# A change to a kernel

A Trainium2 kernel in Tile. Each change is traced through the code before it is run; then its result is given, and at the end why.

## The inputs

From the reference program:

~~~python
D_MODEL = 1024
BATCH = 1
SEQ = 512
DEPTH = 2
GRID_W = 64
Q_BLOCK = 128
N_BRANCHES = 4
BRANCH_WIDTH = 256
A_Q_HEADS = 4
A_KV_HEADS = 2
A_HEAD_DIM = 64
ROPE_THETA = 10000.0
SSM_HEADS = 4
SSM_HEAD_DIM = 64
SSM_GROUPS = 2
SSM_STATE = 128
SSM_CONV = 5
SSM_CHUNK = 128
DIFF_HEADS = 4
DIFF_QK_DIM = 32
DIFF_V_DIM = 64
REL_BUCKETS = 32
REL_MAX_DIST = 128
SGU_GROUPS = 4
SGU_GROUP_DIM = 64
SGU_CHUNK = 128
N_EXPERTS = 16
EC_CAPACITY = 2
D_FF_EXPERT = 1024
PLE_DIM = 256
EPS = 1e-6
IN_SIZES = (
    A_Q_HEADS * A_HEAD_DIM, A_KV_HEADS * A_HEAD_DIM, A_KV_HEADS * A_HEAD_DIM,
    SSM_HEADS * SSM_HEAD_DIM, SSM_HEADS * SSM_HEAD_DIM,
    SSM_GROUPS * SSM_STATE, SSM_GROUPS * SSM_STATE, SSM_HEADS, SSM_HEADS,
    DIFF_HEADS * 2 * DIFF_QK_DIM, DIFF_HEADS * 2 * DIFF_QK_DIM, DIFF_HEADS * DIFF_V_DIM,
    2 * SGU_GROUPS * SGU_GROUP_DIM,
)
IN_WIDTH = sum(IN_SIZES)
CONV_CH = SSM_HEADS * SSM_HEAD_DIM + 2 * SSM_GROUPS * SSM_STATE
HEAD_DIM = 64
BLOCK = 128
def setup_inputs(seed=0):
    out = dict(first_inputs(seed))
    for name, value in second_inputs(seed + 1).items():
        if name != "x":
            out[name + "_2"] = value
    return out
def setup_inputs(seed=0):
    import zlib
    import numpy as np
    out = dict(_drawn_inputs(seed))
    spreads = {}
    factors = {'g_qnorm': 8.0,
     'g_knorm': 8.0,
     'd_skip': 3.976,
     'g_sgu': 2.807,
     'b_spatial': 2.767,
     'g_ple': 4.825,
     'norm_g_2': 8.0,
     'b_ada_2': 6.608,
     'sinks_2': 64.0,
     'w_br_a_2': 2.898,
     'w_br_b_2': 2.775}
    for name, (base, spread) in spreads.items():
        noise = np.random.default_rng([zlib.crc32(name.encode()), seed]).standard_normal(out[name].shape)
        drawn = base * np.exp(spread * noise) if base else spread * noise
        out[name] = __import__('jax').numpy.asarray(drawn.astype(out[name].dtype))
    for name, factor in factors.items():
        out[name] = (out[name] * factor).astype(out[name].dtype)
    return out
~~~

## The kernel

This version passes the check below. Parts that the changes do not touch are left out, as marked.

~~~python
import math
from contextlib import ExitStack, nullcontext
import numpy as np
import concourse.bass as bass
import concourse.tile as tile
from concourse import mybir
from concourse._compat import with_exitstack
FT = mybir.dt.float32
FR = mybir.dt.float32r
AF = mybir.ActivationFunctionType
OP = mybir.AluOpType
AX = mybir.AxisListType
S = 512
D = 1024
KT = 8
NB = 4
P = 128
EPS = 1e-6
NEG = -1e30
GONE = -3e38
# ... lines 21 to 37 left out
def consts():
# ... lines 39 to 63 left out
    r2 = np.stack([np.cos(ang), np.sin(ang)]).astype(f32)
# ... lines 65 to 78 left out
class Net:
    def __init__(self, ctx, tc, ap, stop=None):
# ... lines 81 to 83 left out
        self.sb = E(tc.tile_pool(name="work", bufs=1))
        self.ps = E(tc.tile_pool(name="psum", bufs=1, space=bass.MemoryType.PSUM))
        self.dr = E(tc.tile_pool(name="dram", bufs=1, space=bass.MemoryType.DRAM))
# ... lines 87 to 94 left out
    def ae(self, name, dt=FT):
        return self.sb.tile([P, S + 4], dt, name=name, tag="ae", bufs=NA)[:, :S]
    def pt(self, name, dt=FT):
        return self.sb.tile([P, NB, S], dt, name=name, tag="pt", bufs=NP)
    def sm(self, name, n=8, p=P):
        return self.sb.tile([P, 32], FT, name=name, tag="sm", bufs=16)[:p, :n]
    def sa(self, name, n=8):
        return self.sb.tile([P, 8], FT, name=name, tag="sa", bufs=32)[:, :n]
    def mm(self, name):
        return self.ps.tile([P, S], FT, name=name, tag="mm", bufs=NPM)
    def at(self, name):
        return self.ps.tile([P, S], FT, name=name, tag="at", bufs=NPA)
    def lg2(self, name):
        t = self.ps.tile([P, 2, S], FT, name=name, tag="lg", bufs=NPL)
        return t[:, 0], t[:, 1]
    def act(self, out, in_, func, **kw):
        return self.nc.scalar.activation(out, in_, func, **kw)
# ... lines 112 to 119 left out
    def ts(self, out, a, s1, op0, s2=None, op1=None):
        if op1 is None:
            return self.nc.vector.tensor_scalar(out, a, s1, None, op0=op0)
        return self.nc.vector.tensor_scalar(out, a, s1, s2, op0=op0, op1=op1)
    def stt(self, out, a, s, b, op0, op1):
        return self.nc.vector.scalar_tensor_tensor(out, a, s, b, op0=op0, op1=op1)
    def mat(self, out, lhsT, rhs, start=True, stop=True, **kw):
        return self.nc.tensor.matmul(out, lhsT, rhs, start=start, stop=stop, **kw)
# ... lines 128 to 138 left out
        raw = self.sb.tile([P, 2048], FT, name="wst", tag="wst", bufs=NW)
# ... lines 140 to 148 left out
        h = self.sb.tile([P, 1024], FR, name="wh", tag="wh", bufs=2)
# ... lines 150 to 160 left out
    def mm3(self, out, wh, wl, xh, xl, first, last, wstat=True):
# ... lines 162 to 170 left out
        return self.tc.high_priority(offset=n) if n else nullcontext()
    def proj_fm(self, w, c0, c1, xh, xl, evac, kn=KT, rope=False, early=0, pre=()):
# ... lines 173 to 215 left out
    def split(self, out_h, out_l, src, scale=None):
        if scale is None:
            self.act(out_h, src, AF.Copy)
            self.tt(out_l, src, out_h.bitcast(FT), OP.subtract)
        else:
            self.act(out_h, src, AF.Copy, scale=scale)
            self.stt(out_l, src, scale, out_h.bitcast(FT), OP.mult, OP.subtract)
# ... lines 223 to 226 left out
    def rows(self, r, width=None):
        rb = self.at("rb")
        for tb in range(NB):
            if width is None:
                l = r[:, tb:tb + 1].to_broadcast([P, P])
            else:
                l = width(tb)
            self.mat(rb[:, tb * P:tb * P + P], l, self.ident)
        return rb
    def mean_sq(self, gains=(None,), on=None):
        acc, last = [None] * len(gains), []
        pool = self.tr if len(gains) == 1 else self.ae
        for kt in range(KT):
            for i, g in enumerate(gains):
                sq = pool("sq")
                if g is None:
                    self.act(sq, self.x[kt], AF.Square)
                else:
                    self.act(sq, self.x[kt], AF.Square, scale=g[:, kt:kt + 1])
                if kt == KT - 1:
                    last.append(sq)
                elif acc[i] is None:
                    acc[i] = sq
                else:
                    nx = pool("sqa")
                    (on or self.nc.vector).tensor_tensor(nx, acc[i], sq, op=OP.add)
                    acc[i] = nx
        ps = self.at("ms")
# ... lines 255 to 260 left out
    def rms_cols(self, on=None):
        ms = self.sm("msb", NB)
        self.ts(ms, self.mean_sq(on=on)[0], EPS, OP.add)
        return self.inv_rms(ms, NB)
    def rms_rows(self):
        return self.rows(self.rms_cols())
    def norm(self, g, shift=None, before=None):
        nc = self.nc
        if before is None:
            rb = self.rms_rows()
        else:
            m1, m2 = self.mean_sq((None, before))
            t = self.sm("msb", NB)
            self.ts(t, m1, EPS, OP.add)
# ... lines 275 to 278 left out
            self.ts(t, t, EPS, OP.add)
            self.tt(r12, r1, self.inv_rms(t, NB), OP.mult)
            rb = self.rows(r12)
# ... lines 282 to 285 left out
        xh = self.sb.tile([P, KT, S], FR, name="xh", tag="xh", bufs=1)
        xl = self.sb.tile([P, KT, S], FR, name="xl", tag="xl", bufs=1)
        for kt in range(KT):
            y = self.tr("xn")
            self.stt(y, self.x[kt], g[:, kt:kt + 1], rb, OP.mult, OP.mult)
            if shift is None:
                self.split(xh[:, kt], xl[:, kt], y)
            else:
                self.act(xh[:, kt], y, AF.Identity, bias=shift[:, kt:kt + 1])
                self.stt(xl[:, kt], y, shift[:, kt:kt + 1], xh[:, kt].bitcast(FT), OP.add, OP.subtract)
        return [xh[:, kt] for kt in range(KT)], [xl[:, kt] for kt in range(KT)]
    def norm_raw(self, g):
        xh = self.sb.tile([P, KT, S], FR, name="xh", tag="xh", bufs=1)
        xl = self.sb.tile([P, KT, S], FR, name="xl", tag="xl", bufs=1)
        for kt in range(KT):
            self.act(xh[:, kt], self.x[kt], AF.Copy, scale=g[:, kt:kt + 1])
            self.stt(xl[:, kt], self.x[kt], g[:, kt:kt + 1], xh[:, kt].bitcast(FT), OP.mult, OP.subtract)
        return [xh[:, kt] for kt in range(KT)], [xl[:, kt] for kt in range(KT)]
    def factors(self, on=None):
# ... lines 305 to 307 left out
        self.rb = self.fm("rbs")
        self.copy(self.rb, self.rows(r))
    def fmul(self, out, ps, scale=None, m=P):
        if scale is None:
            self.tt(out[:m], ps[:m], self.rb[:m], OP.mult)
        else:
            self.stt(out[:m], ps[:m], scale, self.rb[:m], OP.mult, OP.mult)
    def tmul(self, out, ps, tb):
        self.flip ^= 1
        if self.flip:
            self.act(out, ps, AF.Copy, scale=self.rt[:, tb:tb + 1])
        else:
            self.ts(out, ps, self.rt[:, tb:tb + 1], OP.mult)
    def setup(self):
        nc, ap = self.nc, self.ap
        self.ident = self.const("ident", [P, P], ap["c_ident"])
        xin = [self.pt("xin%d" % i).rearrange("p a b -> p (a b)").rearrange("p (a b) -> p a b", a=2) for i in range(2)]
        for tb in range(NB):
# ... lines 326 to 358 left out
        for gi, grp in enumerate(groups):
# ... lines 360 to 370 left out
            for name, _ in grp:
# ... lines 372 to 376 left out
        ps = self.mm("vps")
# ... lines 378 to 382 left out
    def t5_bias(self):
        nc, ap = self.nc, self.ap
        t5 = self.pt("t5").rearrange("p a b -> p (a b)")
        nc.scalar.dma_start(t5[:32, :1024], ap["c_t5"])
        rb = self.sm("relb", 4)
        nc.scalar.dma_start(rb[:32], ap["rel_bias"])
        bv = t5[:, 1024:]
        for hf in range(2):
            ps = self.at("t5p")
            self.mat(ps[:4], rb[:32], t5[:32, hf * S:hf * S + S])
            self.act(bv[:4, hf * S:hf * S + S], ps[:4], AF.Copy, scale=math.sqrt(32.0))
        self.t5d = self.dr.tile([4, 1024], FT, name="t5d")
        nc.scalar.dma_start(self.t5d, bv[:4, :1024])
    def phase(self, parts):
        t = self.sb.tile([P, 1792], FT, name="pc", tag="pc", bufs=1)
        out, c = [], 0
        for name, n in parts:
# ... lines 400 to 402 left out
            out.append(v)
# ... lines 404 to 406 left out
        for kt in range(KT):
            self.nc.sync.dma_start(self.xd[kt], self.x[kt])
        self.x = None
    def unpark(self):
        self.x = []
        for kt in range(KT):
            t = self.fm("x%d" % kt)
            self.nc.sync.dma_start(t, self.xd[kt])
            self.x.append(t)
# ... lines 416 to 420 left out
    def branch_out(self, name):
        return [(self.fm(name + "h", FR), self.fm(name + "l", FR)) for _ in range(2)]
    def sgu(self, l, xh, xl, w_in, vv):
        nc, ap = self.nc, self.ap
        u = []
        def ev(i, m, ps):
# ... lines 427 to 429 left out
            u.append(t)
# ... lines 431 to 434 left out
        ws = self.ae("wsp")
        nc.scalar.dma_start(ws.rearrange("p (g s) -> p g s", g=4), ap["w_spatial"][l].rearrange("g t s -> t g s"))
# ... lines 437 to 441 left out
        ps = self.at("wsps")
        for g in range(4):
            self.tp(ps[:, g * P:g * P + P], ws[:, g * P:g * P + P])
        self.copy(wt, ps)
        ms = self.sm("msv", NB)
        for tb in range(NB):
# ... lines 448 to 451 left out
        for tb in range(NB):
            v = vv[tb]
            self.stt(v, v, r[:, tb:tb + 1], gr[:, :256], OP.mult, OP.mult)
        outs = self.branch_out("od")
        for t in range(2):
            ps = self.at("sv")
# ... lines 458 to 468 left out
            self.split(outs[t][0], outs[t][1], y2)
        return outs
    def probs(self, e, s, dst, qb, nk):
        p = self.ae("pn")
        self.ts(p[:, :nk * P], e[:, :nk * P], s, OP.mult)
        self.put_t(p, dst, qb, range(nk))
    def put_t(self, p, dst, qb, kts, off=0):
        kts = list(kts)
        ps = self.at("tp")
        for i, kt in enumerate(kts):
            self.tp(ps[:, i * P:i * P + P], p[:, (kt - off) * P:(kt - off) * P + P])
        self.copy(dst[:, kts[0]:kts[0] + len(kts), qb * P:qb * P + P],
                  ps[:, :len(kts) * P].rearrange("p (k n) -> p k n", k=len(kts)))
    def gqa(self, l, qkv, av):
# ... lines 483 to 493 left out
        for j in range(2):
            for sw in range(2):
# ... lines 496 to 499 left out
                tabs.append(tv)
        rs_ = []
        for tb in range(NB):
            sq = self.ae("sqq")
            self.act(sq[:, :384], qkv[tb][:, :384], AF.Square)
            ms, m2 = self.sm("msq", 6), self.sm("msq2", 6)
            nc.vector.tensor_reduce(ms, sq[:, :384].rearrange("p (h d) -> p h d", h=6), axis=AX.X, op=OP.add)
            self.ts(m2, ms, 1.0 / 64, OP.mult, EPS, OP.add)
            rs_.append(self.inv_rms(m2, 6))
        qkT = [self.fm("qkT%d" % i) for i in range(4)]
        for tb in range(NB):
# ... lines 511 to 539 left out
        outs = self.branch_out("oa")
        for kv in range(2):
            pts = [self.pt("pta%d" % j) for j in range(2)]
            for qb in range(NB):
                es = []
                mx, nm, ss, rs = (self.sa(n, 2) for n in ("mx", "nm", "ss", "rs"))
                lg = self.lg2("lg")
                with self.ahead(60):
                    for j in range(2):
                        self.mat(lg[j], qkT[kv][j * 64:j * 64 + 64, qb * P:qb * P + P], qkT[2 + kv][j * 64:j * 64 + 64, :])
                for j in range(2):
                    nc.vector.tensor_reduce(mx[:, j:j + 1], lg[j], axis=AX.X, op=OP.max)
                self.ts(nm, mx, -0.125, OP.mult)
                for j in range(2):
                    e = self.ae("e")
                    self.act(e, lg[j], AF.Exp, scale=0.125, bias=nm[:, j:j + 1], accum_out=ss[:, j:j + 1])
                    es.append(e)
                nc.vector.reciprocal(rs, ss)
                for j in range(2):
                    self.probs(es[j], rs[:, j:j + 1], pts[j], qb, NB)
            ps = self.at("av")
            for kt in range(NB):
                for j in range(2):
                    self.mat(ps[j * 64:j * 64 + 64], av[:, kt * P + kv * 64:kt * P + kv * 64 + 64], pts[j][:, kt], start=kt == 0, stop=kt == NB - 1)
            self.split(outs[kv][0], outs[kv][1], ps)
        return outs
    def diff_pre(self, l, xh, xl, w_in):
        nc = self.nc
        qd = self.dr.tile([4, 2, P, S], FT, name="qd%d" % l)
        def ev(i, m, ps):
            y, h, l_ = self.tr("cqk"), self.tr("cqkh", FR), self.tr("cqkl", FR)
            self.fmul(y, ps)
            self.split(h, l_, y)
            nc.sync.dma_start(qd[i, 0], h.bitcast(FT))
            nc.sync.dma_start(qd[i, 1], l_.bitcast(FT))
        def stacked(t, j):
            w = self.sb.tile([P, 2048], FR, name="qks", tag="wst", bufs=NW)[:96].rearrange("p (o m n) -> p o m n", o=2, m=2)
            for o_, i, order in ((0, t, (0, 0, 1)), (1, 2 + t, (0, 1, 0))):
                for k, part in enumerate(order):
                    nc.gpsimd.dma_start(w[k * 32:k * 32 + 32, o_], qd[i, part, j * 64:j * 64 + 64].rearrange("(m d) n -> d m n", m=2))
            return w
        o = OFF1[9]
        self.proj_fm(w_in, o, o + 512, xh, xl, ev)
        return stacked
    def diff(self, l, cv, stacked):
# ... lines 585 to 587 left out
        for j, n in enumerate(("lambda_q1", "lambda_k1", "lambda_q2", "lambda_k2")):
            nc.scalar.dma_start(lt[:, j * 32:j * 32 + 32], ap[n][l:l + 1].to_broadcast([P, 32]))
        lp, le, nl = self.sm("lp", 2), self.sm("le", 2), self.sm("nl", 1)
        for j in range(2):
            nc.vector.tensor_tensor_reduce(lt[:, 128 + j * 32:160 + j * 32], lt[:, j * 64:j * 64 + 32], lt[:, j * 64 + 32:j * 64 + 64],
                                           1.0, 0.0, OP.mult, OP.add, lp[:, j:j + 1])
        self.act(le, lp, AF.Exp)
        self.stt(nl, le[:, 1:2], -lam_init, le[:, 0:1], OP.add, OP.subtract)
        gd = self.sm("gd", 1)
        for j in range(2):
            nc.scalar.dma_start(gd[j * 64:j * 64 + 64], ap["g_diff"][l].rearrange("(a b) -> a b", b=1))
# ... lines 599 to 645 stand in the diff
            self.ts(ms, ps[:, :8], EPS, OP.add)
            r = self.inv_rms(ms, 8)
# ... lines 648 to 658 stand in the diff
        self.nc.sync.dma_start(w, w_in[:, o:o + 8].rearrange("(k p) n -> p k n", p=P))
        wz = self.ae("dtz")[:, :256].rearrange("p (k n) -> p k n", k=KT)
        self.nc.gpsimd.memset(wz, 0.0)
        g = self.vec["g_mix"][:, l * 8:l * 8 + 8]
        self.tt(wz[:, :, :8], w, g[:, :, None].to_broadcast([P, KT, 8]), OP.mult)
        ps = self.at("dtp")
        for kt in range(KT):
            q = kt % 4 * 32
            self.mat(ps[q:q + 32], wz[:, kt], self.x[kt], start=kt < 4, stop=kt >= 4)
        v = self.ae("dtv")
        self.act(v, ps, AF.Copy)
        return v
    def ssm(self, l, xh, xl, w_in, dtv, ahead):
# ... lines 672 to 675 left out
        self.ts(hw, cw, 0.5, OP.mult)
        hb = self.sm("hb", 6)
        self.ts(hb, cb, 0.5, OP.mult)
        al, ae = self.sm("al", 8), self.sm("ae", 8)
        nc.scalar.dma_start(al[:, 0:4], ap["a_log_f"][l:l + 1].to_broadcast([P, 4]))
        nc.scalar.dma_start(al[:, 4:8], ap["a_log_b"][l:l + 1].to_broadcast([P, 4]))
        self.act(ae, al, AF.Exp)
# ... lines 683 to 686 left out
        pt = self.at("dtt")
        for tb in range(NB):
            self.mat(pt[:, tb * 8:tb * 8 + 8], dtv[:, tb * P:tb * P + P], self.sel16[:, :8])
# ... lines 690 to 694 left out
        self.tt(vv, pt[:, :32].rearrange("p (c h) -> p c h", c=NB), self.rt[:, :, None].to_broadcast([P, NB, 8]), OP.mult)
        self.tt(vv, vv, dtb[:, None, :].to_broadcast([P, NB, 8]), OP.add)
        self.act(a, v, AF.Abs)
        self.act(e, a, AF.Exp, scale=-1.0)
        self.act(e, e, AF.Ln, bias=1.0)
        self.stt(dl, v, 0.0, e, OP.max, OP.add)
        self.stt(dav, dlv, -1.0, ae[:, None, :].to_broadcast([P, NB, 8]), OP.mult, OP.mult)
        pc = self.at("cums")
# ... lines 703 to 708 left out
        for d_ in range(2):
            self.ts(nacs.rearrange("p (c d h) -> p d c h", c=NB, d=2)[:, d_], pcv[:, d_, 0], -1.0, OP.mult)
            self.act(wend.rearrange("p (c d h) -> p d c h", c=NB, d=2)[:, d_], pcv[:, d_, 1], AF.Exp)
        self.tt(wend, wend, dl, OP.mult)
        xbc = []
        def ev_x(i, m, ps):
# ... lines 715 to 719 left out
            self.ts(y, xp[:, 0:512], hw[:, i:i + 1], OP.mult, hb[:, i:i + 1], OP.add)
            for k in range(1, 5):
                self.stt(y, xp[:, k:k + 512], hw[:, k * 6 + i:k * 6 + i + 1], y, OP.mult, OP.add)
            th = self.ae("th")
            self.act(th, y, AF.Tanh)
            self.stt(y, th, 1.0, y, OP.add, OP.mult)
            xbc.append(y)
# ... lines 727 to 729 left out
        for tb in range(NB):
# ... lines 731 to 739 left out
        outs = self.branch_out("ob")
# ... lines 741 to 744 left out
        for g in range(2):
# ... lines 746 to 752 left out
            for hh in range(2):
                h = g * 2 + hh
                parts = []
                for d_ in range(2):
# ... lines 757 to 761 left out
                    self.act(cd, pr.rearrange("p (c n) -> p c n", c=NB)[:, :, P - 1 if d_ == 0 else 0], AF.Exp)
# ... lines 763 to 765 left out
                    for c in range(NB):
                        self.act(ed[:, c * P:c * P + P], pr[:, c * P:c * P + P], AF.Exp, bias=nacs[:, c * 8 + hd:c * 8 + hd + 1])
                    edv = ed.rearrange("p (c n) -> p c n", c=NB)
                    self.tt(edv, edv, dlv[:, :, hd:hd + 1].to_broadcast([P, NB, P]), OP.mult)
                    parts.append(ed)
# ... lines 771 to 773 left out
                mts.append(mt)
# ... lines 775 to 781 left out
            self.stt(y, xbc[g], dsk[:, g:g + 1], py, OP.mult, OP.add)
            for d_ in range(2):
                order = [0, 1, 2] if d_ == 0 else [3, 2, 1]
                xw = self.ae("xw")
                st = self.ae("st")
                for k, c in enumerate(order):
# ... lines 788 to 792 left out
                for k, c in enumerate(order):
                    self.mat(ps[:, k * P:k * P + P], xb[c][:, 256 + g * P:256 + g * P + P], xw[:, k * P:k * P + P])
                for k, c in enumerate(order):
# ... lines 796 to 798 left out
                    else:
                        for hh in range(2):
                            a = (k - 1) * P + hh * 64
                            self.stt(dst[:, hh * 64:hh * 64 + 64], st[:, a:a + 64], cds[hh, d_][:, c:c + 1],
# ... lines 803 to 810 left out
                self.act(eo, pr, AF.Exp)
                po = self.at("yoff")
                for k, c in enumerate(order):
# ... lines 814 to 818 left out
            ys.append(y)
        def ev_z(i, m, ps):
# ... lines 821 to 824 left out
            self.stt(z, th, 1.0, z, OP.add, OP.mult)
# ... lines 826 to 828 left out
        s0, s1 = self.ae("s0"), self.ae("s1")
        self.act(s0, ys[0], AF.Square)
        self.act(s1, ys[1], AF.Square)
        self.tt(s0, s0, s1, OP.add)
        ps = self.at("mss")
        for tb in range(NB):
            self.mat(ps[:, tb:tb + 1], s0[:, tb * P:tb * P + P], self.inv256)
        ms = self.sm("mss2", NB)
        self.ts(ms, ps[:, :NB], EPS, OP.add)
        rb = self.rows(self.inv_rms(ms, NB))
        for t in range(2):
            y = self.ae("yb")
# ... lines 841 to 847 stand in the diff
        wt = {}
        def prep(d):
            h, l_ = (self.tr(n_, FR).rearrange("p (k n) -> p k n", k=2) for n_ in ("bh", "bl"))
            self.split(h, l_, wt["w"][:, :, d * P:d * P + 2 * P])
            wt[d] = h, l_
        def gate_evac(dt):
            def ev(i, m, ps):
                d = dt + i
                if d == 0:
                    wt["w"] = self.wtile(wb, [(0, D)], [0, 1])
                    prep(0)
                if d % 2 == 0 and d < KT - 2:
                    prep(d + 2)
# ... lines 861 to 866 stand in the diff
                for kt in range(2):
                    self.mm3(pb, bh[:, kt, c], bl[:, kt, c], outs[kt][0], outs[kt][1], kt == 0, kt == 1)
                if first:
                    self.stt(macc[d], th, 1.0, pb, OP.add, OP.mult)
                else:
# ... lines 872 to 882 stand in the diff
            h, l_ = self.fm("mh", FR), self.fm("ml", FR)
            self.split(h, l_, macc[d], scale)
            mh.append(h)
            ml.append(l_)
        self.unpark()
        if before is not None:
            rb = self.rows(self.r1)
            for kt in range(KT):
                self.stt(self.x[kt], self.x[kt], before[:, kt:kt + 1], rb, OP.mult, OP.mult)
        def ev(i, m, ps):
            if gate is None:
                self.tt(self.x[i], self.x[i], ps, OP.add)
            else:
                self.stt(self.x[i], ps, gate[:, i:i + 1], self.x[i], OP.mult, OP.add)
            if fills:
                fills.pop(0)()
        self.proj_fm(w, 0, D, mh, ml, ev)
    def mix1(self, l, fills):
        self.fills = fills
# ... lines 902 to 904 left out
        xh, xl = self.norm_raw(self.vec["g_mix"][:, l * 8:l * 8 + 8])
        self.factors()
        cv = [self.fm("cv%d" % i) for i in range(2)]
        vv = [self.fm("vv%d" % i) for i in range(2)]
        ob = self.ssm(l, xh, xl, w_in, dtv, cv + vv)
        if l == 0:
            self.t5_bias()
        def ev_cv(i, tb, ps):
            c = tb % 2 * 256
            if i:
                self.act(vv[tb // 2][:, c:c + 256], ps, AF.Gelu_apprx_tanh, scale=self.rt[:, tb:tb + 1])
            else:
                self.tmul(cv[tb // 2][:, c:c + 256], ps, tb)
        self.proj_tm(w_in, [(OFF1[11], OFF1[12]), (OFF1[12] + 256, OFF1[13])], xh, xl, ev_cv)
        cv = [cv[tb // 2][:, tb % 2 * 256:tb % 2 * 256 + 256] for tb in range(NB)]
        vv = [vv[tb // 2][:, tb % 2 * 256:tb % 2 * 256 + 256] for tb in range(NB)]
        od = self.sgu(l, xh, xl, w_in, vv)
        macc = [self.fm("macc%d" % d) for d in range(KT)]
        self.claim(*macc)
        qkv = [self.fm("qkv%d" % tb) for tb in range(NB)]
        av = self.fm("av")
        def ev_qkv(i, tb, ps):
            if i == 0:
                self.tmul(qkv[tb][:, :256], ps, tb)
            else:
                self.tmul(qkv[tb][:, 256:384], ps[:, :P], tb)
                self.tmul(av[:, tb * P:tb * P + P], ps[:, P:], tb)
        self.proj_tm(w_in, [(0, 256), (256, 512)], xh, xl, ev_qkv)
# ... lines 933 to 941 stand in the diff
        nc, ap = self.nc, self.ap
        order = [(w_[pr * 2 + j], k2) for pr in range(8)
                 for w_ in (ap["w_exp_gate"][l], ap["w_exp_up"][l], ap["w_exp_down"][l])
                 for k2 in range(4) for j in range(2)]
        ready, half = [], []
        def load():
            to = plan.pop(0) if plan else "wst"
            src, k2 = order.pop(0)
            src = src.rearrange("(c p k) n -> c p k n", p=P, k=2)[k2]
            if to in ("fm", "tr", "ae"):
                t = [getattr(self, to)("we") for _ in range(4)]
# ... lines 953 to 955 left out
                ready.append(lambda k, h: t[k * 2 + h])
            elif to == "wh":
# ... lines 958 to 960 left out
                ready.append(lambda k, h: t[k][:, h * S:h * S + S])
            else:
                if to == "pt":
                    t = self.pt("we").rearrange("p a b -> p (a b)").rearrange("p (k n) -> p k n", k=2)
                elif to == "x":
# ... lines 966 to 969 left out
                    t = half.pop(0)
                else:
                    t = self.sb.tile([P, 2048], FT, name="wst", tag="wst", bufs=NW).rearrange("p (k n) -> p k n", k=2)
                nc.sync.dma_start(t, src)
                ready.append(lambda k, h: t[:, k, h * S:h * S + S])
        def take():
            if not ready:
                load()
            return ready.pop(0)
# ... lines 979 to 984 left out
        for _ in FIRST:
            load()
        xes = [[self.fm("xe") for _ in range(4)] for _ in range(2)]
# ... lines 988 to 994 left out
        lg = self.at("rlg")
        for kt in range(KT):
            q = kt % 4 * 32
            self.mat(lg[q:q + 32], wz[:, kt], self.x[kt], start=kt < 4, stop=kt >= 4)
        rt = self.rms_cols()
        lf = self.tr("rlf")
        self.act(lf, lg, AF.Copy)
        lt = self.at("rlt")
        for tb in range(NB):
            self.mat(lt[:, tb * 16:tb * 16 + 16], lf[:, tb * P:tb * P + P], self.sel16)
        mx, sm, rs = self.sm("rmx", 4), self.sm("rsm", 4), self.sm("rrs", 4)
# ... lines 1006 to 1009 left out
        nc.vector.tensor_reduce(mx, afv, axis=AX.X, op=OP.max)
        self.tt(afv, afv, mx[:, :, None].to_broadcast([P, NB, 16]), OP.subtract)
        self.act(aff, aff, AF.Exp)
        nc.vector.tensor_reduce(sm, afv, axis=AX.X, op=OP.add)
        nc.vector.reciprocal(rs, sm)
        self.tt(afv, afv, rs[:, :, None].to_broadcast([P, NB, 16]), OP.mult)
        at = self.at("aft")
        for tb in range(NB):
# ... lines 1018 to 1027 left out
        for hf in range(2):
            for tb in range(NB):
# ... lines 1030 to 1033 left out
                self.act(y, ps, AF.Copy, scale=rt[:, tb:tb + 1])
# ... lines 1035 to 1037 left out
        for _ in range(2):
            load()
        st = self.at("slt")
        for tb in range(NB):
            self.tp(st[:, tb * 16:tb * 16 + 16], w[:16, tb * P:tb * P + P])
        ms = self.sb.tile([P, 64], FT, name="chosen", tag="chosen", bufs=1)
        self.ts(ms, st[:, :64], 0.0, OP.is_lt)
        cn = self.at("cnt")
        self.mat(cn[:, :64], self.tri[:, 0], ms, start=True, stop=False, skip_group_check=True)
        for tb in range(1, NB):
# ... lines 1048 to 1050 left out
        slot = self.sb.tile([P, 64], FT, name="slot", tag="slot", bufs=1)
        self.tt(slot, cn[:, :64], ms, OP.mult)
        oh = [self.pt("oh%d" % hx, FR) for hx in range(2)]
# ... lines 1054 to 1059 left out
        def gather(g4, d2, xs):
# ... lines 1061 to 1070 left out
            for i in range(2):
                dt = d2 * 2 + i
                o = slice(i * 256, i * 256 + 256)
                if i:
                    self.act(t[:, o], ps[:, o], AF.Copy, scale=self.gm2[:, l * 8 + dt:l * 8 + dt + 1])
                else:
                    self.ts(t[:, o], ps[:, o], self.gm2[:, l * 8 + dt:l * 8 + dt + 1], OP.mult)
            xs.append(t)
# ... lines 1079 to 1099 left out
        def step(kind):
            if kind == 0 and sc:
                sc.pop(0)()
            elif kind == 1 and ga:
                ga.pop(0)()
            elif late and pr >= 6:
                late.pop(0)()
        xs, nxt = [], []
        onehot(0)
        for pr in range(8):
# ... lines 1110 to 1114 left out
            for d2 in part:
                ga.append(lambda g4=g4, d2=d2, nx=nxt: gather(g4, d2, nx))
            xc = pr % 2 * P
            pss = []
            for _ in range(2):
                two = self.lg2("eu") if pss else [self.mm("eg%d" % i) for i in range(2)]
                for k2 in range(4):
                    ts = [take() for j in range(2)]
                    if pr == 0 and not pss:
                        gather(0, k2, xs)
                    for k in range(2):
                        kt = k2 * 2 + k
                        e = xs[kt // 2][:, kt % 2 * 256 + xc:kt % 2 * 256 + xc + P]
                        for fh in range(2):
                            for j in range(2):
                                self.mat(two[fh][j * 64:j * 64 + 64], e[:, j * 64:j * 64 + 64],
                                         ts[j](k, fh), start=kt == 0, stop=kt == KT - 1)
                    step(k2 % 2 * 2)
                pss.append(two)
            hts = []
            for fh in range(2):
# ... lines 1136 to 1141 left out
                pt = self.at("hdt")
                for k in range(4):
                    self.tp(pt[:, k * P:k * P + P], hd[:, k // 2 * 256 + k % 2:k // 2 * 256 + 256:2])
                ht = self.ae("ht")
                self.copy(ht, pt)
                hts.append(ht)
            py = [self.mm("ey%d" % i) for i in range(2)]
            for k2 in range(4):
                ts = [take() for j in range(2)]
                for k in range(2):
                    ft = k2 * 2 + k
                    for dh in range(2):
                        for j in range(2):
                            self.mat(py[dh][j * 64:j * 64 + 64], hts[ft // 4][:, ft % 4 * P + j * 64:ft % 4 * P + j * 64 + 64],
                                     ts[j](k, dh), start=ft == 0, stop=ft == KT - 1)
# ... lines 1157 to 1162 left out
            for dh in range(2):
                yh, yl = self.tr("yh", FR), self.tr("yl", FR)
                self.split(yh, yl, py[dh], tn[1])
                for d in (0, 2):
                    sc.append(lambda i=dh * 4 + d, yh=yh, yl=yl, oht=tn[0]: [scatter(i + j, yh, yl, oht) for j in range(2)])
# ... lines 1168 to 1171 left out
    def ple_pre(self, l):
# ... lines 1173 to 1175 left out
        def turn():
            for i in range(2):
                ph.append(self.fm("ph%d" % i, FR))
                pl.append(self.fm("pl%d" % i, FR))
# ... lines 1180 to 1182 left out
                self.split(ph[i], pl[i], ps)
        wt = []
        pin = [self.ae("pin") for _ in range(2)]
        for tb in range(NB):
            nc.scalar.dma_start(pin[tb // 2][:, tb % 2 * 256:tb % 2 * 256 + 256], ap["p"][l, 0, tb * P:tb * P + P])
        def part(i):
            if i == 0:
                wt.append(self.pt("wple").rearrange("p a b -> p (a b)").rearrange("p (k n) -> p k n", k=2))
                nc.sync.dma_start(wt[0], ap["w_ple"][l].rearrange("(k p) n -> p k n", p=P))
            if i % 4 == 0:
                wt.append(self.wsplit([(0, 2, 0, S, wt[0][:, :, i * P:i * P + S])], 2, S))
# ... lines 1194 to 1198 left out
            pw.append(self.fm("pw%d" % i))
            self.act(pw[-1], ps, AF.Copy, scale=0.5)
        gate = []
        def gate_w():
            t = self.pt("wpg").rearrange("p a b -> p (a b)").rearrange("p (k n) -> p k n", k=KT)
            nc.sync.dma_start(t, ap["w_ple_gate"][l].rearrange("(k p) n -> p k n", p=P)[:, :, :256])
            gate.append(t)
        def gate_split():
            t = gate.pop(0)
            for i in range(2):
                gate.append(self.wsplit([(0, KT, 0, P, t[:, :, i * P:i * P + P])], KT, P))
        return pw, gate, [turn] + [lambda i=i: part(i) for i in range(KT)] + [gate_w, gate_split]
    def ple(self, l, pw, gate):
        xh, xl = self.norm_raw(self.vec["g_ple"][:, l * 8:l * 8 + 8])
        held = []
        def ev(i, m, ps):
            held.append(ps)
            if i == 0:
                return
            if i == 1:
                self.factors()
                end(0)
            end(i)
        def end(i):
            ps = held[i]
            th = self.tr("pth")
            self.fmul(th, ps, 0.5)
            self.act(th, th, AF.Tanh)
            self.stt(th, th, 1.0, pw[i], OP.add, OP.mult)
            self.tt(self.x[i], self.x[i], th, OP.add)
# ... lines 1229 to 1233 left out
    def ada(self, l):
        nc, ap = self.nc, self.ap
        if l == 0:
            c = self.vec["c"]
            th, hc = self.sm("cth", 8), self.sm("chf", 8)
            self.act(th, c, AF.Tanh, scale=0.5)
            self.ts(hc, c, 0.5, OP.mult)
            self.cz = self.const("cz", [P, KT])
            self.stt(self.cz, th, 1.0, hc, OP.add, OP.mult)
# ... lines 1243 to 1245 left out
        def start(n):
            t = self.pt("wada").rearrange("p a b -> p (a b)").rearrange("p (k n) -> p k n", k=KT)
            nc.sync.dma_start(t, ap["w_ada_2"][l].rearrange("(k p) n -> p k n", p=P)[:, :, n * 256:n * 256 + 256])
            if n % 2 == 0:
                acc.append(self.ae("adac"))
            a = acc[-1][:, n % 2 * 256:n % 2 * 256 + 256]
            for k in range(KT):
                self.act(t[:, k], t[:, k], AF.Copy, scale=self.cz[:, k:k + 1])
# ... lines 1254 to 1256 left out
        def end():
            ps = self.at("ada")
            for j in range(24):
                self.mat(ps[:, j:j + 1], acc[j // 4][:, j % 4 * P:j % 4 * P + P], self.one)
            self.act(mod, ps[:, :24], AF.Copy)
            nc.gpsimd.tensor_tensor(mod, mod, self.vec["b_ada"][:, l * 24:l * 24 + 24], op=OP.add)
            g = self.vec["norm_g"][:, l * 8:l * 8 + 8]
            nc.gpsimd.tensor_tensor(gs, mod[:, 8:16], g, op=OP.mult)
            nc.gpsimd.tensor_tensor(gs, gs, g, op=OP.add)
        return mod, gs, [lambda n=n: start(n) for n in range(12)], end
# ... lines 1267 to 1276 left out
    def rope_heads(self, w, c0, c1, xh, xl, dst):
        hold = []
        def ev(i, m, ps):
            hold.append(ps)
# ... lines 1281 to 1287 left out
        self.proj_fm(w, c0, c1, xh, xl, ev, rope=True)
    def silu_mul(self, w, c0, xh, xl, raw, name):
        out = []
        def ev(i, m, ps):
            z, th = self.tr("sz"), self.tr("sth")
            self.act(z, ps, AF.Copy, scale=0.5)
            self.act(th, ps, AF.Tanh, scale=0.5)
            self.stt(z, th, 1.0, z, OP.add, OP.mult)
            self.tt(z, z, raw[i], OP.mult)
            h, l = self.fm(name + "h", FR), self.fm(name + "l", FR)
            self.split(h, l, z)
            out.append((h, l))
        self.proj_fm(w, c0, c0 + 512, xh, xl, ev)
        return out
    def index(self, w, xh, xl):
        nc = self.nc
        iq = [self.fm("iq%d" % i) for i in range(2)]
        ik = self.fm("ik")
        iw = self.sm("iw", 16)
        def ev(i, m, ps):
            o1, o2 = self.rot(ps[0:32], ps[32:64], 32, slice(0, 32), slice(32, 64))
            for r in (0, 64):
                nc.gpsimd.dma_start(ik[r:r + 32], o1[:32])
                nc.gpsimd.dma_start(ik[r + 32:r + 64], o2[:32])
            t = self.ae("iwf")
            self.act(t[64:68], ps[64:68], AF.Copy, scale=1.0 / 16)
            pt = self.at("iwt")
            for tb in range(NB):
                nc.tensor.transpose(pt[:, tb * 4:tb * 4 + 4], t[64:68, tb * P:tb * P + P], self.ident[64:68, 64:68])
            nc.vector.tensor_copy(iw, pt[:, :16])
        self.proj_fm(w, OFF2[5], OFF2[7], xh, xl, ev)
        self.rope_heads(w, OFF2[4], OFF2[5], xh, xl, iq)
        return iq, ik, iw
    def scores(self, iq, ik, iw):
# ... lines 1322 to 1324 left out
        for qb in range(1, NB):
            nk = (qb + 1) * P
            acc = hold[:, qb * S - S:qb * S]
            for h in range(4):
                if h % 2 == 0:
                    two = self.lg2("ix")
                    for j in range(2):
                        self.mat(two[j][:, :nk], iq[h // 2][j * 64:j * 64 + 64, qb * P:qb * P + P], ik[j * 64:j * 64 + 64, :nk])
# ... lines 1333 to 1335 left out
                self.stt(acc[:, :nk], t[:, :nk], iw[:, qb * 4 + h:qb * 4 + h + 1],
# ... lines 1337 to 1344 left out
    def soft_pair(self, t, qb, q, k, krow, kts, mask, pts, sink=None):
        nc = self.nc
        n = len(kts) * P
        mx, nm, ss, rs = (self.sa(x, 2) for x in ("mx", "nm", "ss", "rs"))
        es = []
        lg = self.lg2("lg")
# ... lines 1351 to 1371 left out
    def dsa(self, w, xh, xl, idx):
# ... lines 1373 to 1381 left out
        for t in range(4):
            pts = [self.pt("pta%d" % j) for j in range(2)]
# ... lines 1384 to 1389 left out
        t = self.sb.tile([P, 2048], FT, name=name, tag="wst", bufs=NW)
# ... lines 1391 to 1393 left out
        ps = self.at("av")
        for kt in range(NB):
# ... lines 1396 to 1400 left out
    def swa_attn(self, l, w, xh, xl):
# ... lines 1402 to 1408 left out
        wh, wl = self.wsplit([(0, KT, 0, 64, kk[:, :, 0]), (0, KT, 64, P, kk[:, :, 1])], KT, P)
        ps = self.mm("bk")
        for kt in range(KT):
# ... lines 1412 to 1417 left out
        wh, wl = self.wsplit([(0, KT, 0, P, t[:, :, P:])], KT, P)
        ps = self.mm("bv")
        for kt in range(KT):
# ... lines 1421 to 1423 left out
        pt = self.at("bvt")
        for tb in range(NB):
# ... lines 1426 to 1430 left out
        for t in range(4):
            kv = t // 2
            pts = [self.pt("ptb%d" % j) for j in range(2)]
# ... lines 1434 to 1445 left out
    def stick(self, w, xh, xl):
# ... lines 1447 to 1454 left out
        for t in range(4):
            pts = [self.pt("ptc%d" % j) for j in range(2)]
# ... lines 1457 to 1497 left out
    def layer2(self, l, mod, gs, before=None):
        ap = self.ap
        w = ap["w_in_2"][l]
        xh, xl = self.norm(gs, mod[:, :8], before)
        self.park()
        oa = self.dsa(w, xh, xl, self.index(w, xh, xl))
        ob = self.swa_attn(l, w, xh, xl)
        ya = self.silu_mul(w, OFF2[3], xh, xl, oa, "ya")
        oc = self.stick(w, xh, xl)
        macc = [self.fm("macc%d" % d) for d in range(KT)]
# ... lines 1508 to 1510 left out
        yc = self.silu_mul(w, OFF2[14], xh, xl, oc, "yc")
# ... lines 1512 to 1515 left out
        for kt in range(KT):
# ... lines 1517 to 1524 left out
        for tb in range(NB):
# ... lines 1526 to 1528 left out
        for tb in range(NB):
# ... lines 1530 to 1536 left out
        for tb in range(NB):
# ... lines 1538 to 1545 left out
def tile_kernel(ctx, tc, ap, stop=None):
# ... lines 1547 to 1551 left out
    for l in range(L):
        if not blk2:
            mod, gs, fills, end = n.ada(l)
# ... lines 1555 to 1562 left out
        if blk2:
            mod, gs, fills, end = n.ada(l)
# ... lines 1565 to 1598 left out
~~~

## The check

Each version is built for the chip and then run in the instruction-level simulator with its race detector on. The run must end, and the outputs must be finite and agree with the reference within bounds. A version can fail by a data race, a semaphore race, a deadlock, NaN or inf, wrong values, a read of memory that it has not written, or a refusal by the build. The simulator fills memory that was never written with NaN and refuses most reads of bytes that still belong to an earlier tile. Tile gives a tile its slot at its first write; tiles of one tag take their slots in the order in which the code first writes them, while other ready work may be reordered; a deadlock over slots is found when the kernel is built.

## Change 1, to the kernel above

~~~diff
--- before.py
+++ after.py
@@ -599,47 +599,67 @@
         gd2 = self.sm("gd2", 1)
         self.ts(gd2, gd, 1.0 - lam_init, OP.mult)
         scale = 32.0 ** -0.5
-        ob = []
         outs = self.branch_out("ocs")
-        for t in range(2):
-            strip = self.pt("strip").rearrange("p a b -> p (a b)")
-            sv = strip[:, :1792].rearrange("p (h n) -> p h n", h=2)
-            d = self.t5d[:]
-            nc.scalar.dma_start(sv, bass.AP(tensor=d.tensor, offset=d.offset + t * 2048, ap=[[1, P], [1024, 2], [1, 896]]))
-            pts = [self.pt("ptc%d" % j) for j in range(2)]
-            for j in range(2):
-                w = stacked(t, j)
-                for qb in range(NB):
-                    off = 384 - qb * P
-                    es = []
-                    mx, nm, ss, rs, r2 = (self.sa(n, 2) for n in ("mx", "nm", "ss", "rs", "r2"))
-                    lg = self.lg2("lg")
-                    for m in range(2):
-                        ps = lg[m]
-                        self.mat(ps, w[:, 0, m, qb * P:qb * P + P], w[:, 1, m])
-                        e = self.ae("e")
-                        nc.vector.tensor_tensor_reduce(e, ps, sv[:, j, 384 - off:896 - off][:, ::-1], scale, GONE, OP.add, OP.max, mx[:, m:m + 1])
-                        es.append(e)
-                    self.ts(nm, mx, -1.0, OP.mult)
-                    for m in range(2):
-                        self.act(es[m], es[m], AF.Exp, bias=nm[:, m:m + 1], accum_out=ss[:, m:m + 1])
-                    nc.vector.reciprocal(rs, ss)
-                    self.ts(r2[:, 0:1], rs[:, 1:2], nl, OP.mult)
-                    p = self.ae("pn")
-                    self.ts(p, es[0], rs[:, 0:1], OP.mult)
-                    self.stt(p, es[1], r2[:, 0:1], p, OP.mult, OP.add)
-                    self.put_t(p, pts[j], qb, range(NB))
+        pts, sv, ws, left, ends = {}, {}, {}, [], []
+        order = [(t, j) for t in range(2) for j in range(2)]
+        def fetch(t, j):
+            ws[t, j] = stacked(t, j)
+            if j == 0:
+                strip = self.pt("strip").rearrange("p a b -> p (a b)")
+                sv[t] = strip[:, :1792].rearrange("p (h n) -> p h n", h=2)
+                d = self.t5d[:]
+                nc.scalar.dma_start(sv[t], bass.AP(tensor=d.tensor, offset=d.offset + t * 2048, ap=[[1, P], [1024, 2], [1, 896]]))
+        def weights(t, j, qb):
+            if qb == 0 and j == 0:
+                if t == 0:
+                    fetch(0, 0)
+                pts[t] = [self.pt("ptc%d" % j) for j in range(2)]
+            w = ws[t, j]
+            off = 384 - qb * P
+            es = []
+            mx, nm, ss, rs, r2 = (self.sa(n, 2) for n in ("mx", "nm", "ss", "rs", "r2"))
+            lg = self.lg2("lg")
+            for m in range(2):
+                ps = lg[m]
+                self.mat(ps, w[:, 0, m, qb * P:qb * P + P], w[:, 1, m])
+                e = self.ae("e")
+                nc.vector.tensor_tensor_reduce(e, ps, sv[t][:, j, 384 - off:896 - off][:, ::-1], scale, GONE, OP.add, OP.max, mx[:, m:m + 1])
+                es.append(e)
+            if qb == 1 and (t, j) != order[-1]:
+                n = order[order.index((t, j)) + 1]
+                if n[1]:
+                    fetch(*n)
+            if qb == NB - 1 and j and not t:
+                fetch(1, 0)
+            self.ts(nm, mx, -1.0, OP.mult)
+            for m in range(2):
+                self.act(es[m], es[m], AF.Exp, bias=nm[:, m:m + 1], accum_out=ss[:, m:m + 1])
+            nc.vector.reciprocal(rs, ss)
+            self.ts(r2[:, 0:1], rs[:, 1:2], nl, OP.mult)
+            p = self.ae("pn")
+            self.ts(p, es[0], rs[:, 0:1], OP.mult)
+            self.stt(p, es[1], r2[:, 0:1], p, OP.mult, OP.add)
+            left.append((t, j, qb, p))
+        def taken():
+            if ends:
+                ends.pop()()
+            if not left:
+                return
+            t, j, qb, p = left.pop(0)
+            self.put_t(p, pts[t][j], qb, range(NB))
+            if qb == NB - 1 and j:
+                close(t)
+        def close(t):
             ps = self.at("av")
             for kt in range(NB):
                 for j in range(2):
                     h = t * 2 + j
-                    self.mat(ps[j * 64:j * 64 + 64], cv[kt][:, h * 64:h * 64 + 64], pts[j][:, kt], start=kt == 0, stop=kt == NB - 1)
+                    self.mat(ps[j * 64:j * 64 + 64], cv[kt][:, h * 64:h * 64 + 64], pts[t][j][:, kt], start=kt == 0, stop=kt == NB - 1)
             o_ = self.ae("oc%d" % t)
             self.copy(o_, ps)
-            ob.append(o_)
             ps = self.at("msc")
             sq = self.ae("sqc")
-            self.act(sq, ob[t], AF.Square)
+            self.act(sq, o_, AF.Square)
             for tb in range(NB):
                 self.mat(ps[:, tb * 2:tb * 2 + 2], sq[:, tb * P:tb * P + P], self.ones64)
             ms = self.sm("msc2", 8)
@@ -648,11 +668,13 @@
             rx = self.ae("rx")
             rv = r.rearrange("p (c h) -> p c h", c=NB)
             nc.vector.tensor_copy(rx.rearrange("p (c h d) -> p c h d", c=NB, h=2), rv[:, :, :, None].to_broadcast([P, NB, 2, 64]))
-            rb = self.rows(None, lambda tb: rx[:, tb * P:tb * P + P])
-            y = self.ae("yc")
-            self.stt(y, ob[t], gd2, rb, OP.mult, OP.mult)
-            self.split(outs[t][0], outs[t][1], y)
-        return outs
+            def end():
+                rb = self.rows(None, lambda tb: rx[:, tb * P:tb * P + P])
+                y = self.ae("yc")
+                self.stt(y, o_, gd2, rb, OP.mult, OP.mult)
+                self.split(outs[t][0], outs[t][1], y)
+            ends.append(end)
+        return outs, [(lambda t=t, j=j, qb=qb: weights(t, j, qb), taken) for t, j in order for qb in range(NB)], taken
     def dt_mul(self, l, w_in):
         o = OFF1[7]
         w = self.ae("dtw")[:, :64].rearrange("p (k n) -> p k n", k=KT)
@@ -841,7 +863,7 @@
             self.stt(y, ys[t], self.vec["g_ssm"][:, l * 2 + t:l * 2 + t + 1], rb, OP.mult, OP.mult)
             self.split(outs[t][0], outs[t][1], y)
         return outs
-    def merge1(self, l, n, outs, xh, xl, macc, first):
+    def merge1(self, l, n, outs, xh, xl, macc, first, rounds=()):
         ap = self.ap
         wg = ap["w_branch_gate"][l]
         wb = ap["w_branch"][l, n]
@@ -861,6 +883,8 @@
                 th = self.tr("gth")
                 self.fmul(th, ps, 0.5)
                 self.act(th, th, AF.Tanh)
+                if rounds:
+                    rounds[d][0]()
                 bh, bl = wt[d // 2 * 2]
                 pb = self.mm("br")
                 c = slice(d % 2 * P, d % 2 * P + P)
@@ -872,11 +896,14 @@
                     t = self.tr("gb")
                     self.stt(t, th, 1.0, pb, OP.add, OP.mult)
                     self.tt(macc[d], macc[d], t, OP.add)
+                if rounds:
+                    rounds[d][1]()
             return ev
         for dt in range(0, KT, 2):
             self.proj_fm(wg, n * D + dt * P, n * D + dt * P + 2 * P, xh, xl, gate_evac(dt))
-            if n in (0, 2):
-                self.fills.pop(0)()
+            if n == 2:
+                for _ in range(2):
+                    self.fills.pop(0)()
     def add_out(self, w, macc, scale, gate=None, fills=(), before=None):
         mh, ml = [], []
         for d in range(KT):
@@ -933,9 +960,11 @@
         stacked = self.diff_pre(l, xh, xl, w_in)
         oa = self.gqa(l, qkv, av)
         self.merge1(l, 1, ob, xh, xl, macc, True)
-        oc = self.diff(l, cv, stacked)
-        self.merge1(l, 3, od, xh, xl, macc, False)
-        self.merge1(l, 0, oa, xh, xl, macc, False)
+        oc, rounds, taken = self.diff(l, cv, stacked)
+        self.merge1(l, 3, od, xh, xl, macc, False, rounds[:8])
+        self.merge1(l, 0, oa, xh, xl, macc, False, rounds[8:])
+        taken()
+        taken()
         self.merge1(l, 2, oc, xh, xl, macc, False)
         self.add_out(ap["w_out"][l], macc, 0.5, fills=fills)
     def moe(self, l, fill, late):
~~~

### Trace

1. The hunks in order.
 - `diff`: the nested loops become closures `fetch`, `weights`, `taken`, `close` and `end`. They touch tags `wst` (stacked q/k), `pt` (strip, `ptc`), `ae` (`e`, `pn`, `oc`, `sqc`, `rx`, `yc`), `sa`, `sm`, PSUM `lg` and `at`, and the fm tiles `outs` and `cv`.
 - `diff` now returns `outs`, a list of 16 pairs, and `taken`.
 - `merge1`: new parameter `rounds`; `rounds[d][0]()` runs after the tanh, `rounds[d][1]()` after the accumulation into `macc[d]`.
 - `merge1`: fills are popped only for `n == 2`, two per `dt`.
 - `mix1`: merges 3 and 0 carry `rounds[:8]` and `rounds[8:]`; two bare `taken()` calls follow; then merge 2 reads `oc`.

2. Is every round run exactly once, and by valid index? `order` is (0,0),(0,1),(1,0),(1,1), with four `qb` each, so 16 pairs. In `merge1`, `d = dt + i` with dt in 0,2,4,6 and i in 0,1 covers 0 to 7. Slices of eight match. The lambda binds `t=t, j=j, qb=qb` as defaults, so no late binding. Merge 1 and merge 2 pass no rounds, and `if rounds:` skips them. Counts agree.

3. Is `ws[t, j]` always present when read?
 - Round 0 is (0,0,0): `fetch(0, 0)` runs first.
 - Round 1, qb 1: next is (0,1), `n[1]` is 1, so `fetch(0, 1)`; first use is round 4.
 - Round 5, qb 1 of (0,1): next is (1,0), `n[1]` is 0, no fetch.
 - Round 7: `qb == NB - 1 and j and not t` gives `fetch(1, 0)`, used in round 8.
 - Round 9: `fetch(1, 1)`, used in round 12. In rounds 12 to 15 the pair is `order[-1]` and the last test fails since t is 1.
 `sv[0]` is set in round 0 and `sv[1]` in round 7, both under `j == 0`. Each of the four keys is written once, before its reader.

4. Does `taken` lag behind, so that something is left over? In round 0 `weights` appends one entry, and `taken` in the same `ev` pops it, so `left` is empty after each round. Round 7 has qb 3 and j 1: `put_t`, then `close(0)`, which appends `end`. Round 8's `taken` runs that `end` first, then `put_t` of (1,0,0) into `pts[1][0]`. Round 15's `taken` runs `close(1)`. The first bare `taken()` runs its `end`; `left` is empty and it returns. The second finds nothing. Merge 2 therefore reads all four `outs` tiles after their split has been written in code order.

5. Do the closures see the right names? `end` uses `rx`, `o_` and `t` of its own `close` call, and `outs`, `gd2` of `diff`. `close` reads `pts[t][j]` with its local j. In `weights`, the `j` of `[self.pt("ptc%d" % j) for j in range(2)]` stays inside the comprehension, so the later `ws[t, j]` and `sv[t][:, j, ...]` still use the parameter. The middle of `close`, which the diff does not show, uses `ms`, `ps` and `r`, all local to it. `self.rows(None, ...)` takes the `width` branch and never touches `r`. Names resolve.

6. Are all P columns written before `close` reads them? `put_t(p, pts[t][j], qb, range(NB))` writes [:, 0:4, qb*128 : qb*128+128]; four qb for each j fill [P,4,512]. `close(t)` comes after the put_t of (t,1,3), the eighth of that t. No hole to read as NaN.

7. Can the `wst` tag deadlock? This is the sharpest question, as NW is not printed. Held in code order during merge 3: `wt["w"]` from d 0 to `prep(6)` at d 4, stack (0,0) to round 3, stack (0,1) from round 1 to round 7, stack (1,0) from round 7 on, and presumably gate weights from `proj_fm`, whose body is left out. Take a tight NW of 2: `w` and (0,0) fill it. Stack (0,1) then waits for (0,0), whose readers are the logits of rounds 2 and 3. Those logits need `lg`, `ae`, `sa`, `at` and `ptc`, and none of these is fed by the gate result; the tanh tile is on `tr`. The gate of dt 2 would next wait for `w` or (0,1); the logits of rounds 4 to 7 can again go ahead and free (0,1). Ready work may be reordered, so no cycle closes through the printed lines. A bigger NW only loosens it.

8. Does `pt` close a cycle? First writes run strip0, ptc0, ptc1, strip1, then ptc0', ptc1'. Strip0's last reader is round 7's `tensor_tensor_reduce`, and in `weights` it stands before `fetch(1, 0)`; strip1 may take its slot. The second `ptc` pair is first written by round 8's `put_t`, after `close(0)` has read the first pair. Three slots suffice. The `wada` tiles come from fills, which now start in merge 2, after the last `ptc` reader.

9. `ae`: `o_` and `rx` of t 0 live from round 7 to round 8's `taken`, across two `e` and one `pn`. With `yc` that is six or so live tiles. NA is not printed, but in round 8 the release of `e` depends on the writes of `pn`, and that of `pn` on `put_t`, neither on `end`'s `yc`: `pn` of round 8 can be written only after `e`, and `end` itself needs just one more `ae` (`yc`), written before the next round's. The passing `ssm` appends six `xbc` tiles of width 512 whose tag is on left-out lines, so that gives no bound. What is printed shows no dependence of `end` on later `ae` tiles.

10. PSUM. `weights` uses only `lg` and `taken` only `at`, while the visible merge code uses `mm`. `av`, `msc` and `rb` are sequential, each evacuated where it stands; `rb` is allocated inside `end`, so it is not held across a round. The `av` groups for j 0 and 1 sit on partitions 0-63 and 64-127, which are different quadrants. The Trainium skill's PSUM page has `first_mm` clear a bank times the quadrants written, so neither start clears the other's bits. Tile orders the engines on each bank.

11. `fm` lifetimes: `cv` is now read until `close(1)`, two tiles more through the merges, while the four `ocs` tiles are first written from round 8 on, after merge 3's last `mm3` on `od`. From merge 3 on, net pressure does not grow past the old level, where `ocs`, `od` and `oa` coexisted. `nl` and `gd2` on `sm` are held longer, but the only `sm` tiles taken between are `msc2` and those of `inv_rms`, against 16 slots.

12. Fills: earlier four in n 0 and four in n 2; now two for each of four `dt` in n 2, again eight, in the same order. `add_out` still guards with `if fills`. No empty pop appears.

13. Data order: the `qd` reads and the `t5d` reads keep their tiles and merely move later. Softmax arithmetic, `bias`, `accum_out` and the reversed strip view are unchanged; `macc` sums in the same order 1, 3, 0, 2. Values should match.

14. Weighing: no printed line gives a fault. The riskiest new access is merge 2's read of `oc`, returned before being written; the first bare `taken()`, running the last `end`, closes it. The remaining risk is slots of `wst` and `ae`, whose counts are unseen; a deadlock would be the likeliest failure. The forecast is a pass.

Verdict before the run: it passes the check (chance of passing: 84 in 100).

### Result

The version passed the check. It also gave the right result on a Trainium2 chip.

## Why change 1 passed

A near version deadlocked:

~~~text
DeadlockException: Deadlock detected!
Tile pc_15170 (needed by I-15171, InstDMACopy from kernel.py::401) is waiting for a slot of tag 'pc' (without tag= or offset=, a tile's tag is its name) of pool 'work' (bufs=1); all of that tag's slots are held by pc_180.
Tile wada_3674 (needed by I-3675, InstDMACopy from kernel.py::1276) is waiting for a slot of tag 'pt' of pool 'work' (bufs=3); all of that tag's slots are held by ptc0_3241, ptc1_3242, strip_3147.
Tile lg_3795 (needed by I-3796, InstMatmult from kernel.py::127) is waiting for a slot of tag 'lg' (without tag= or offset=, a tile's tag is its name) of pool 'psum' (bufs=1); all of that tag's slots are held by lg_3727.
[cut]
~~~

From that version to this one:

~~~diff
--- before.py
+++ after.py
@@ -902,6 +902,7 @@
         for dt in range(0, KT, 2):
             self.proj_fm(wg, n * D + dt * P, n * D + dt * P + 2 * P, xh, xl, gate_evac(dt))
-            if n in (0, 2):
-                self.fills.pop(0)()
+            if n == 2:
+                for _ in range(2):
+                    self.fills.pop(0)()
     def add_out(self, w, macc, scale, gate=None, fills=(), before=None):
         mh, ml = [], []
~~~

The place that could break is the `pt` tag. The message gives it `bufs=3`, and the rounds hold all three for long: a strip and two `ptc` tiles. Those `ptc` tiles are freed only by `close(t)`, in the last round of each `t`.

The near version still popped a fill after each `dt` when `n` was 0. Each fill's `start` takes `t = self.pt("wada")`. The message shows `wada_3674` waiting with all slots "held by ptc0_3241, ptc1_3242, strip_3147". The `ptc1` of the second pair is first written by round 12's `put_t`, so the `wada` that waits on it belongs to the pop after `dt` 4 of merge 0, which comes after rounds 12 and 13; the tiles are released only by round 15.

Waiting alone is no cycle. The likely link back is `acc.append(self.ae("adac"))`: `adac` shares tag `ae` with the `e` and `pn` of later rounds and stands before them in code order. Its write, on left-out lines, likely needs `wada`. Those rounds then cannot run, which fits `lg_3795` waiting on `lg_3727`. The message is cut, so this link is not named.

`if n == 2:` starts fills only after the rounds and both `taken()` calls, so every `ptc` reader precedes the first `wada` in code order. The rule, first writes of one tag in code order, is Tile's, stated in the check. This version passed, also on the chip.

The trace in hindsight. Step 8 decided it: `wada` starts "in merge 2, after the last `ptc` reader", which is the line the near version lacks. Step 12 recounts the fills rightly: four plus four before, two for each of four `dt` now. One detail of step 8 is false: round 8's `put_t` first writes only the `ptc0` of the second pair, and its `ptc1` is first written by round 12's.

Step 14 named the read of `oc` as riskiest, while the near run points to `pt` slots; the trace did not follow what a fill inside merge 0 would do to `ae` order. Steps 7 and 9 rested on unprinted NW and NA, and step 11 on the unseen `inv_rms`. The pass settles those doubts for the built sizes.

To carry over. When a loop is spread out as rounds inside other work, list every tile that other work first writes in the same tags while the rounds' tiles are held. Check that none that those rounds in turn wait for, directly or through the order of another tag, stands, in code order, before the rounds that free the slots it needs.
